# A change to a kernel

A Trainium2 kernel in Tile. Each change is traced through the code before it is run; then its result is given, and at the end why.

## The inputs

From the reference program:

~~~python
D_MODEL = 1024
BATCH = 1
SEQ = 2048
DEPTH = 1
CTX_LEN = 256
GRID_W = 64
D_INNER = 2 * D_MODEL
W_POOL = D_INNER // 2
W_SSD = D_INNER - W_POOL
POOL_WINDOWS = (2, 4, 8, 16)
N_POOL_GROUPS = len(POOL_WINDOWS)
POOL_GROUP_W = W_POOL // N_POOL_GROUPS
SSD_HEADDIM = 64
SSD_HEADS = W_SSD // SSD_HEADDIM
SSD_GROUPS = 4
SSD_HEADS_PER_GROUP = SSD_HEADS // SSD_GROUPS
D_STATE = 128
D_CONV = 4
CONV_LEFT = D_CONV // 2
CHUNK = 128
N_DIR = 2
GN = SSD_GROUPS * D_STATE
CONV_DIM = W_SSD + 2 * GN
OFF_POOL_Z = W_POOL
OFF_SSD_Z = 2 * W_POOL
OFF_XBC = 2 * W_POOL + W_SSD
OFF_DT = OFF_XBC + CONV_DIM
PROJ_DIM = OFF_DT + N_DIR * SSD_HEADS
EPS = 1e-6
kernel_name = "hybrid_pool_ssd_prefix_dit_block"
_first_inputs = setup_inputs
_narrow_inputs = setup_inputs
~~~

The reference program's inputs, by name, type and shape:

~~~text
x: float32 [1, 2048, 1024]
c: float32 [1, 1024]
ctx: float32 [1, 256, 1024]
c_ctx: float32 [1024]
norm_w: float32 [1, 1024]
w_ada: float32 [1, 1024, 3072]
b_ada: float32 [1, 3072]
w_in: float32 [1, 1024, 5152]
conv_w: float32 [1, 4, 2048]
conv_b: float32 [1, 2048]
a_log: float32 [1, 2, 16]
dt_bias: float32 [1, 2, 16]
d_skip: float32 [1, 16]
ssd_norm_w: float32 [1, 1024]
pool_w: float32 [1, 4, 256, 256]
pool_scale: float32 [1, 1024]
w_out: float32 [1, 2048, 1024]
final_norm_w: float32 [1024]
~~~

## The kernel

This version passes the check below. Parts that the changes do not touch are left out, as marked.

~~~python
from contextlib import ExitStack
import concourse.bass as bass
import concourse.tile as tile
from concourse import mybir
from concourse.masks import make_identity
from concourse._compat import with_exitstack
F32 = mybir.dt.float32
F32R = mybir.dt.float32r
AF = mybir.ActivationFunctionType
ALU = mybir.AluOpType
PSUM = bass.MemoryType.PSUM
DRAM = bass.MemoryType.DRAM
EPS = 1e-6
T = 2048
NCH = 16
NC2 = 18
WINDOWS = (2, 4, 8, 16)
@with_exitstack
def hybrid_block(ctx, tc, d, out):
    nc = tc.nc
    P = 128
    cpool = ctx.enter_context(tc.tile_pool(name="cpool", bufs=1))
    hmp = ctx.enter_context(tc.tile_pool(name="hmp", bufs=4))
    psum = ctx.enter_context(tc.tile_pool(name="psum", bufs=4, space=PSUM))
    drp = ctx.enter_context(tc.tile_pool(name="drp", bufs=1, space=DRAM))
    def slot(name, shape, dt):
        return hmp.tile(shape, dt, tag="slot", name=name)
    def pp(name):
        return psum.tile([P, 512], F32, tag="pp", name=name)
    def aux(name):
        return psum.tile([P, 512], F32, tag="aux", name=name)
    def const(name, shape, src=None, dt=F32, pool=None):
        t = (pool or cpool).tile(shape, dt, tag=name, bufs=1, name=name)
        if src is not None:
            nc.sync.dma_start(t, src)
        return t
    def dram(name, shape):
        return drp.tile(shape, F32, tag=name, name=name)
    def mm(o, l, r, start, stop):
        nc.tensor.matmul(o, l, r, start=start, stop=stop)
    s_xt = dram("s_xt", [NC2 * P, 1024])
# ... lines 42 to 54 left out
    rpool = rstack.enter_context(tc.tile_pool(name="rawp", bufs=2, side="right"))
    wpool = wstack.enter_context(tc.tile_pool(name="wpool", bufs=2, side="right"))
    dstack = ExitStack()
    dp = dstack.enter_context(tc.tile_pool(name="dtp", bufs=1, side="right"))
    cstack = ExitStack()
    cp = cstack.enter_context(tc.tile_pool(name="convp", bufs=3, side="right"))
    start = ExitStack()
    sp = start.enter_context(tc.tile_pool(name="startp", bufs=2))
    ccol = const("ccol", [P, 8, 2], d["ccol"])
    ident = const("ident", [P, P])
    make_identity(nc, ident)
    ones = sp.tile([P, P], F32, tag="ones", bufs=1, name="ones")
# ... lines 67 to 73 left out
    srow = sp.tile([P, 8, 32], F32, tag="srow", bufs=1, name="srow")
    nc.gpsimd.memset(srow, 0.0)
    def exp_table(after):
        with tc.issue_after(after.ins):
            nc.scalar.preload_act_table_set("natural_log_exp_and_others")
    exp_table(nc.scalar.activation(scol, ccol, AF.Silu))
    nc.vector.tensor_copy(srow[:, :, 0:2], scol)
    def rsqrt(pool, ms, n, nm):
        v = pool.tile([P, n], F32, tag="rv", name=f"rv{nm}")
        t = pool.tile([P, 2, n], F32, tag="rt", name=f"rt{nm}")
        *_, r = logrsqrt(pool, ms, v, t, n, nm, nc.vector)
        return r
    def logrsqrt(pool, ms, v, t, n, nm, eng):
        r = pool.tile([P, n], F32, tag="rr", name=f"rr{nm}")
# ... lines 88 to 95 left out
        nc.scalar.activation(r, r, AF.Exp, scale=-0.5)
# ... lines 97 to 103 left out
        eng.tensor_tensor(r, r, v, op=ALU.mult)
        yield r
    def diag(r, n, nm):
        dg = cp.tile([P, 512], F32, tag="cacc", name=f"dg{nm}")[:, 0:n * P]
        for j in range(n):
            nc.scalar.activation(dg[:, j * P:(j + 1) * P], ident, AF.Copy, scale=r[:, j:j + 1])
        return dg
    def ada_rows(ps, wa, k):
        for j in range(4):
            nc.tensor.matmul(ps[32 * j:32 * j + 32, :], srow[:, k, :], wa[:, j * 512:(j + 1) * 512],
                             start=k == 0, stop=k == 7, tile_position=(0, 32 * j), skip_group_check=True)
    class Tokens:
        def __init__(s, h, n, src, who, nm, raw=None, share=6):
            s.share = share
            s.h, s.n, s.src, s.who, s.nm, s.whole = h, n, src, who, nm, raw
        def load(s):
            nc.sync.dma_start(s.whole, s.src)
        def raw(s, k):
            if s.whole is not None:
                return s.whole[:, k, :]
            if k % 2 == 0:
                s.piece = rpool.tile([P, 2, s.n], F32, tag="wraw", name=f"raw_{s.nm}_{k}")
                nc.sync.dma_start(s.piece, s.src[:, k:k + 2, :])
            return s.piece[:, k % 2, :]
        def square(s, k):
            eng, first = (nc.gpsimd, 0) if k < s.share else (nc.vector, s.share)
            start = k == first
            sq = sp.tile([P, s.n], F32, tag=f"sqa{first > 0}" if start else "sq", bufs=1 if start else 2,
                         name=f"sq_{s.nm}_{k}")
            s.last = nc.scalar.activation(sq, s.raw(k), AF.Square, scale=1.0 / 32.0)
            if start:
                s.acc[first] = sq
            else:
                eng.tensor_tensor(s.acc[first], s.acc[first], sq, op=ALU.add)
        def squares(s):
            s.acc = {}
            order = (6, 7, 0, 1, 2, 3, 4, 5) if s.share == 6 else (4, 5, 0, 1, 6, 7, 2, 3)
            for k in order:
                s.square(k)
                yield
            nc.vector.tensor_tensor(s.acc[0], s.acc[0], s.acc[s.share], op=ALU.add)
        def mean(s):
            s.ms = aux(f"ms_{s.nm}")
            nt = s.n // P
            for j in range(nt):
                mm(s.ms[:, j:j + 1], s.acc[0][:, j * P:(j + 1) * P], ones[:, 0:1], True, True)
            v = sp.tile([P, nt], F32, tag="rv", name=f"rv{s.nm}")
            t = sp.tile([P, 2, nt], F32, tag="rt", name=f"rt{s.nm}")
            for r in logrsqrt(sp, s.ms[:, 0:nt], v, t, nt, s.nm, nc.vector if s.nm in ("c", "l0") else nc.gpsimd):
                yield
            s.dg = diag(r, nt, s.nm)
        def spread(s):
            s.pr = aux(f"rstd_{s.nm}")
            mm(s.pr[:, 0:s.n], ones, s.dg, True, True)
        def modulate(s):
            w = slice(s.who, s.who + 1)
            tts = []
            for k in range(10):
                if k < 8:
                    tt = sp.tile([P, s.n], F32, tag="tt", bufs=3, name=f"tt_{s.nm}_{k}")
# ... lines 164 to 171 left out
    def raw_weights(src, nm):
        raw = rpool.tile([P, 8, P], F32, tag="wraw", name=f"wraw_{nm}")
        nc.sync.dma_start(raw, src)
        return raw
    def split_weights(raw, nm, eng=nc.gpsimd):
        w = wpool.tile([P, 2, 8, P], F32R, tag="w", name=f"w_{nm}")
        nc.scalar.copy(w[:, 0], raw)
        eng.tensor_tensor(w[:, 1], raw, w[:, 0].bitcast(F32), op=ALU.subtract)
        return w
    def weights(src, nm):
        return split_weights(raw_weights(src, nm), nm)
    def project(ps, w, hm, between=None):
        for k in range(8):
            if between:
                between()
            mm(ps, w[:, 0, k, :], hm[:, 0, k, :], k == 0, False)
            mm(ps, w[:, 0, k, :], hm[:, 1, k, :], False, False)
            mm(ps, w[:, 1, k, :], hm[:, 0, k, :], False, k == 7)
    def project_dt(hm, n, c0, nm):
        ps = pp(f"pdt_{nm}")
        for k in range(8):
            mm(ps[:, 0:n], wd[:, k, :], hm[:, 0, k, :], k == 0, False)
            mm(ps[:, 0:n], wd[:, k, :], hm[:, 1, k, :], False, k == 7)
        yield
        dtc = sp.tile([64, 512], F32, tag="sq", name=f"dtc_{nm}")
        nc.scalar.copy(dtc[:, 0:n], ps[0:64, 0:n])
        yield
        pt = aux(f"pt_{nm}")
        for i in range(n // P):
            mm(pt[:, i * 32:(i + 1) * 32], dtc[:, i * P:(i + 1) * P], eye2, True, True)
        yield
        nc.vector.tensor_copy(dt_raw[:, c0:c0 + n // P, :].rearrange("p c h -> p (c h)"), pt[:, 0:n // 4])
    def conv_store(acc, u, ct, c0, n):
        if ct < 12:
            nc.vector.transpose(u[:, 0:n], acc)
            dst, col = (s_xt, ct * P) if ct < 8 else (s_bt, (ct - 8) * P)
            dst = dst[c0 * P:c0 * P + n, :].rearrange("(b j) c -> j b c", j=32)
            for a in range(4):
                nc.sync.dma_start(dst[:, :, col + 32 * a:col + 32 * a + 32],
                                  u[32 * a:32 * a + 32, 0:n].rearrange("j (b i) -> j b i", i=32))
        if ct >= 8:
            g, j = (ct - 8) % 4, (ct - 8) // 4
            nc.scalar.dma_start(s_bc[c0:c0 + n // P, g, :, j, :].rearrange("c p t -> p c t"),
                                acc.rearrange("p (c t) -> p c t", t=P))
    def conv(u, n, ct, c0):
        acc = cp.tile([P, 512], F32, tag="cacc", name=f"cacc_{ct}_{c0}")[:, 0:n]
        nc.scalar.activation(acc, u[:, 0:n], AF.Identity, scale=conv_w[:, ct, 0:1], bias=conv_b[:, ct:ct + 1])
        for k in range(1, 4):
            nc.vector.scalar_tensor_tensor(acc, u[:, k:k + n], conv_w[:, ct, k:k + 1], acc,
                                           op0=ALU.mult, op1=ALU.add)
        nc.scalar.activation(acc, acc, AF.Silu)
        conv_store(acc, u, ct, c0, n)
    class Columns:
        def __init__(s, ct):
            s.ct, s.u, s.ready, s.ps = ct, None, [], {}
        def spill(s, ps, c0, n):
            u = cp.tile([P, 516], F32, tag="u", bufs=5, name=f"us{s.ct}_{c0}")[:, 0:n]
            nc.scalar.copy(u, ps[:, 0:n])
            nc.sync.dma_start(s_raw[s.ct, :, c0:c0 + n], u)
        def recall(s, b):
            u = cp.tile([P, 516], F32, tag="u", bufs=5, name=f"ur{s.ct}_{b}")
            n = 256 if b == 4 else 512
            lo, hi = (0 if b in (0, 4) else 2), (0 if b in (3, 4) else 1)
            if not lo:
                nc.gpsimd.memset(u[:, 0:2], 0.0)
            if not hi:
                nc.gpsimd.memset(u[:, n + 2:n + 3], 0.0)
            nc.sync.dma_start(u[:, 2 - lo:n + 2 + hi], s_raw[s.ct, :, 512 * b - lo:512 * b + n + hi])
            conv(u, n, s.ct, 4 * b)
        def context(s):
            s.pc = pp(f"pc{s.ct}")
            project(s.pc[:, 0:256], s.w, hc)
        def context_out(s):
            u = cp.tile([P, 516], F32, tag="u", bufs=5, name=f"uc{s.ct}")
            nc.gpsimd.memset(u[:, 0:2], 0.0)
            nc.gpsimd.memset(u[:, 258:260], 0.0)
            nc.scalar.copy(u[:, 2:258], s.pc[:, 0:256])
            s.ready.append((u, 256, s.ct, 16))
        def block(s, b):
            s.ps[b] = pp(f"px{s.ct}_{b}")
            project(s.ps[b], s.w, hm[b])
        def block_out(s, b):
            u = cp.tile([P, 516], F32, tag="u", bufs=5, name=f"u{s.ct}_{b}")
            nc.scalar.copy(u[:, 2:514], s.ps[b])
            if b == 0:
                nc.gpsimd.memset(u[:, 0:2], 0.0)
            else:
                nc.gpsimd.tensor_copy(u[:, 0:2], s.u[:, 512:514])
                nc.gpsimd.tensor_copy(s.u[:, 514:515], u[:, 2:3])
                s.ready.append((s.u, 512, s.ct, 4 * (b - 1)))
            if b == 3:
                nc.gpsimd.memset(u[:, 514:515], 0.0)
                s.ready.append((u, 512, s.ct, 12))
            s.u = u
        def conv(s):
            while s.ready:
                conv(*s.ready.pop(0))
    hc = dp.tile([P, 2, 8, 256], F32R, tag="hc", name="hc")
    dt_raw = const("dt_raw", [P, NC2, 32], pool=dp)
    wd = sp.tile([P, 8, P], F32R, tag="wd", bufs=1, name="wd")
    ctxt = Tokens(hc, 256, d["ctxT"], 1, "c", wpool.tile([P, 8, 256], F32, tag="w", name="xc"))
# ... lines 273 to 275 left out
    def latent(b, raw=None):
        tok.append(Tokens(None, 512, d["xT"][b], 0, f"l{b}", raw, (4, 4, 6, 6)[b]))
        if raw is not None:
            tok[b].load()
    def latent_slot(b):
        tok[b].h = slot(f"hm{b}", [P, 2, 8, 512], F32R)
        hm.append(tok[b].h)
    xs = slot("xs", [P, 2, 8, 512], F32)
    maps_wl = [cp.tile([P, 516], F32, tag="u", bufs=5, name=f"wl{g}")[:, 0:512].rearrange("p (a b) -> p a b", a=2)
               for g in range(4)]
    def map_input(g):
        src = cu[:, 2048 * g:2048 * g + 2048] if g < 2 else xs[:, 1, 4 * g - 8:4 * g - 4].rearrange("p a b -> p (a b)")
        return src.rearrange("p (a b) -> p a b", a=2)
    def map_result(g):
        return cu[:, 2048 * (g ^ 2):2048 * (g ^ 2) + 2048].rearrange("p (k t) -> p k t", k=8)
    def map_load(g):
        nc.sync.dma_start(maps_wl[g], d["pool_w"][g])
        nc.sync.dma_start(map_input(g), d["w_uT"][g])
    def pool_map(g):
        for k in range(8):
            ps = pp(f"pw{g}_{k}")
            for a in range(2):
                mm(ps[:, 0:256], map_input(g)[:, a, k * P:(k + 1) * P], maps_wl[g][:, a, :], a == 0, a == 1)
            nc.scalar.copy(map_result(g)[:, k, :], ps[:, 0:256])
    def map_store(g):
        for a in range(2):
            nc.sync.dma_start(s_wp[2 * g + a], map_result(g)[:, :, a * P:(a + 1) * P])
    def load_ada(k):
        nc.sync.dma_start(ada[k // 4][:, k % 4, :], d["w_ada"][k * P:(k + 1) * P, 0:2048])
    cols = [Columns(ct) for ct in range(16)]
    map_load(0)
    latent(0, xs[:, 0])
    ctxt.load()
    map_load(1)
    norm_w = const("norm_w", [P, 8], d["norm_w"], pool=dp)
# ... lines 311 to 319 left out
    draw = cp.tile([P, 516], F32, tag="u", bufs=5, name="draw")[:, 0:256].rearrange("p (k h) -> p k h", k=8)
# ... lines 321 to 326 left out
    conv_b = const("conv_b", [P, 16], d["conv_b"], pool=dp)
    dtb_row = const("dtb_row", [P, 32], d["dt_bias"].broadcast_to([P, 32]), pool=dp)
    a_row = const("a_row", [P, 32], d["a_log"].broadcast_to([P, 32]), pool=dp)
    nc.vector.memset(wd.bitcast(F32), 0.0)
    pm = pp("pm")
    pool_map(0)
    squares = tok[0].squares()
    for _ in range(4):
        next(squares)
    def rows(*ks):
        for k in ks:
            ada_rows(pm, ada[k // 4][:, k % 4, :], k)
    for _ in squares:
        pass
    chain = tok[0].mean()
    next(chain)
    for _ in ctxt.squares():
        pass
    for _ in chain:
        pass
    pool_map(1)
    tok[0].spread()
    rows(0, 1)
    for _ in ctxt.mean():
# ... lines 351 to 356 left out
    rows(4, 5)
    ctxt.spread()
    cols[0].w = split_weights(raws[0], "x0")
    rows(6, 7)
    pmc = aux("pmc")
    mrow = sp.tile([P, 512], F32, tag="tt", bufs=3, name="mrow")
    nc.vector.tensor_copy(mrow, pm)
    for i in range(4):
        nc.tensor.transpose(pmc[:, i * P:(i + 1) * P], mrow[:, i * P:(i + 1) * P], ident)
    nc.vector.tensor_tensor(mod.rearrange("p (j i) w -> p j i w", i=4),
                            pmc.rearrange("p (i j w) -> p j i w", i=4, j=4)[:, :, :, 0:2],
                            b_mod.rearrange("p (j i) -> p j i", i=4).unsqueeze(3).broadcast_to([P, 4, 4, 2]),
                            op=ALU.add)
    nc.vector.scalar_tensor_tensor(acol, mod[:, 8:16, :], 1.0,
                                   norm_w.unsqueeze(2).broadcast_to([P, 8, 2]),
                                   op0=ALU.add, op1=ALU.mult)
    cols[1].w = split_weights(raws[1], "x1")
# ... lines 374 to 387 left out
    def ahead(*blocks):
        for b in blocks:
            yield from tok[b].squares()
            yield from tok[b].mean()
            tok[b].spread()
    for b in range(4):
        if b > 0:
# ... lines 395 to 418 left out
    tabs = ctx.enter_context(tc.tile_pool(name="tabs", bufs=1))
# ... lines 420 to 426 left out
    af_t = const("af_t", n4, pool=tabs)
    ee_t = const("ee_t", n4, pool=tabs)
    dec_t = const("dec_t", n4, pool=tabs)
    nrb_t = const("nrb_t", [P, NCH, 16], pool=tabs)
    def dt_tables():
        nc.vector.tensor_tensor(
            dt_t.rearrange("p d c h -> p c d h"), dt_raw.rearrange("p c (d h) -> p c d h", h=16),
            dtb_row.rearrange("p (d h) -> p d h", h=16).unsqueeze(1).broadcast_to([P, NC2, 2, 16]), op=ALU.add)
        u, z, q = ee_t, dec_t, af_t
        nc.vector.scalar_tensor_tensor(u, dt_t, -1.0, dt_t, op0=ALU.mult, op1=ALU.max)
        yield
        nc.scalar.activation(u, u, AF.Exp, scale=-1.0)
        nc.scalar.activation(a_row, a_row, AF.Exp)
        yield
        nc.vector.tensor_scalar(z, u, 2.0, None, op0=ALU.add)
# ... lines 442 to 449 left out
        nc.vector.scalar_tensor_tensor(dt_t, dt_t, 0.0, q, op0=ALU.max, op1=ALU.add)
        adt = ee_t
        nc.vector.tensor_scalar(a_row, a_row, -1.0, None, op0=ALU.mult)
        nc.vector.tensor_tensor(
            adt, dt_t, a_row.rearrange("p (d h) -> p d h", h=16).unsqueeze(2).broadcast_to(n4), op=ALU.mult)
        for s, tri in ((0, triU), (1, triL)):
            ps = aux(f"cum{s}")
            mm(ps[:, 0:288], tri, adt[:, s].rearrange("p c h -> p (c h)"), True, True)
            nc.vector.tensor_copy(af_t[:, s].rearrange("p c h -> p (c h)"), ps[:, 0:288])
        nc.sync.dma_start(s_af, af_t)
        nc.sync.dma_start(dec_t[:, 0], s_af[127:128, 0].broadcast_to([P, NC2, 16]))
        nc.sync.dma_start(dec_t[:, 1], s_af[0:1, 1].broadcast_to([P, NC2, 16]))
        nc.vector.tensor_scalar(nrb_t, af_t[:, 1, 0:NCH, :], -1.0, None, op0=ALU.mult)
        yield
        nc.scalar.activation(ee_t, af_t, AF.Exp)
        nc.scalar.activation(dec_t, dec_t, AF.Exp)
        for s in range(2):
            for a in range(2):
                pt = aux(f"rowt{s}{a}")
                nc.tensor.transpose(
                    pt[:, 0:P], af_t[:, s, 8 * a:8 * a + 8, :].rearrange("p c h -> p (c h)"), ident)
                rt = cp.tile([P, 516], F32, tag="u", bufs=5, name=f"rt{s}{a}")
                rt = rt[:, 0:P]
# ... lines 473 to 475 left out
    gp = gstack.enter_context(tc.tile_pool(name="gatep", bufs=1))
    gacc = gp.tile([P, 1024], F32, tag="gacc", name="gacc")
    def gate_row(k):
        wg = rpool.tile([P, 1024], F32, tag="wraw", name=f"wg{k}")
# ... lines 480 to 484 left out
        if k == 7:
            brow = rpool.tile([1, 1024], F32, tag="wraw", name="brow")
            nc.sync.dma_start(brow, d["b_g"])
            nc.vector.tensor_tensor(gacc[0:1, :], gacc[0:1, :], brow, op=ALU.add)
            for j in range(2):
                gb = aux(f"gb{j}")
                mm(gb, allone, gacc[:, 512 * j:512 * j + 512], True, True)
                nc.scalar.copy(gacc[:, 512 * j:512 * j + 512], gb)
    def prep(k):
        hi, lo = room[:, k % 2, 0, :], room[:, k % 2, 1, :]
        raw = lo.bitcast(F32)
        nc.sync.dma_start(raw, d["w_out"][k * P:(k + 1) * P, :])
        leave()
        nc.vector.scalar_tensor_tensor(raw, raw, rowscale[:, k:k + 1], gacc, op0=ALU.mult, op1=ALU.mult)
        nc.scalar.copy(hi, raw)
        nc.gpsimd.tensor_tensor(lo, raw, hi.bitcast(F32), op=ALU.subtract)
        done.append((s_wo[k], room[:, k % 2]))
    done = []
    def leave():
        for dst, w in done:
            nc.sync.dma_start(dst, w.bitcast(F32))
        done.clear()
# ... lines 507 to 509 left out
    for ct in range(2, 16):
# ... lines 511 to 518 left out
        elif ct == 12:
            room = dp.tile([P, 2, 8, 256], F32R, tag="hc", name="wos")
# ... lines 521 to 536 left out
    tabs2 = ctx.enter_context(tc.tile_pool(name="tabs2", bufs=1))
    dskip = const("dskip", [P, 16], d["d_skip"].broadcast_to([P, 16]), pool=tabs2)
    mcol = const("mcol", [P, 1], pool=tabs2)
    nc.vector.memset(mcol, 1.0 / 256.0)
    hst = const("hst", [P, 4, 256], pool=tabs2)
    def h4(t):
        return t.rearrange("p (h q) -> p h q", q=64)
    def decb(s, c, g):
        return dec_t[:, s, c, 4 * g:4 * g + 4].unsqueeze(2).broadcast_to([P, 4, 64])
    def sweep(bp):
        items = [(c, g) for g in range(4) for c in (16, 17)]
        items += [(c, g) for c in range(NCH - 1, -1, -1) for g in range(4)]
        hb, s0, held = {}, {}, []
        w_t = const("w_t", n4, pool=bp)
        for s, l in ((0, 127), (1, 0)):
            nc.sync.dma_start(w_t[:, s], s_af[l:l + 1, s].broadcast_to([P, NC2, 16]))
        nc.vector.tensor_tensor(w_t, w_t, af_t, op=ALU.subtract)
        yield
        with tc.issue_after(silus[-1].ins):
            nc.scalar.activation(w_t, w_t, AF.Exp)
        nc.vector.tensor_tensor(w_t, w_t, dt_t, op=ALU.mult)
        def fetch(c, g):
            xt = bp.tile([P, 256], F32, tag="xt", bufs=3, name=f"xt{c}_{g}")
            nc.sync.dma_start(xt, s_xt[c * P:c * P + P, 256 * g:256 * g + 256])
            bl = bp.tile([P, P], F32, tag="bl", bufs=3, name=f"bl{c}_{g}")
            nc.sync.dma_start(bl, s_bt[c * P:c * P + P, P * g:P * g + P])
            return xt, bl
        def first(c, g, xt, bl):
            bt = bp.tile([P, 2, P], F32R, tag="bt", name=f"bt{c}_{g}")
            nc.scalar.copy(bt[:, 0], bl)
            nc.vector.tensor_tensor(bt[:, 1], bl, bt[:, 0].bitcast(F32), op=ALU.subtract)
            xw = bp.tile([P, 2, 4, 64], F32, tag="xw", name=f"xw{c}_{g}")
            for s in range(2):
                nc.vector.tensor_tensor(
                    xw[:, s], h4(xt),
                    w_t[:, s, c, 4 * g:4 * g + 4].unsqueeze(2).broadcast_to([P, 4, 64]), op=ALU.mult)
            xw = xw.rearrange("p s h q -> p (s h q)")
            xh = bp.tile([P, 512], F32R, tag="xh", name=f"xh{c}_{g}")
            nc.scalar.copy(xh, xw)
            xr = bp.tile([P, 512], F32R, tag="xr", name=f"xr{c}_{g}")
            nc.gpsimd.tensor_tensor(xr, xw, xh.bitcast(F32), op=ALU.subtract)
            tk = bp.tile([P, 2, 256], F32, tag="tk", bufs=3, name=f"tkw{c}_{g}") if c < NCH else None
            if c < NCH:
                nc.gpsimd.tensor_tensor(h4(tk[:, 0, :]), h4(xt),
                                        dskip[:, 4 * g:4 * g + 4].unsqueeze(2).broadcast_to([P, 4, 64]), op=ALU.mult)
            return tk, bt, xh, xr
        def second(c, g, tk, bt, xh, xr):
            ps = aux(f"st{c}_{g}")
            mm(ps, bt[:, 0], xh, True, False)
            mm(ps, bt[:, 1], xh, False, False)
            mm(ps, bt[:, 0], xr, False, True)
            if c == 16:
                s0[g] = bp.tile([P, 512], F32, tag="xw", name=f"s0_{g}")
                nc.scalar.copy(s0[g], ps)
                return
            if c == 17:
                nc.vector.tensor_tensor(h4(hst[:, g]), h4(s0[g][:, 0:256]), decb(0, 17, g), op=ALU.mult)
                nc.vector.tensor_tensor(hst[:, g], hst[:, g], ps[:, 0:256], op=ALU.add)
                hb[g] = bp.tile([P, 256], F32, tag="hb", bufs=5, name=f"hb_{g}")
                nc.vector.tensor_tensor(h4(hb[g]), h4(ps[:, 256:512]), decb(1, 16, g), op=ALU.mult)
                nc.vector.tensor_tensor(hb[g], hb[g], s0[g][:, 256:512], op=ALU.add)
                return
            nc.scalar.copy(tk[:, 1, :], ps[:, 0:256])
            nc.scalar.dma_start(s_tok[c, g, :, 0:2, :], tk)
            nc.sync.dma_start(s_tok[c, g, :, 2, :], hb[g])
            if c > 0:
                nh = bp.tile([P, 256], F32, tag="hb", bufs=5, name=f"hb{c}_{g}")
# ... lines 604 to 606 left out
        fetched = [fetch(*items[0])]
        for k, it in enumerate(items):
            if k + 1 < len(items):
                fetched.append(fetch(*items[k + 1]))
# ... lines 611 to 616 left out
    def z_product(w, j, b, between=None):
        ps = pp(f"pz{j}_{b}")
        project(ps, w, hm[b], between)
        return ps
    def z_gate(t, ps, j, b):
        silu = nc.scalar.activation(t, ps, AF.Silu)
        nc.scalar.dma_start(s_bc[4 * b:4 * b + 4, j // 2, :, 2 + j % 2, :].rearrange("c p t -> p c t"),
                            t.rearrange("p (c t) -> p c t", t=P))
        return silu
    def z_block(ep, w, j, b, between=None):
        t = ep.tile([P, 512], F32, tag="ev", name=f"z{j}_{b}")
        return z_gate(t, z_product(w, j, b, between), j, b)
    with tc.tile_pool(name="sweepp", bufs=2) as bp, tc.tile_pool(name="evp", bufs=3) as ep:
# ... lines 630 to 632 left out
        def between():
            count[0] += 1
            if count[0] * len_sweep >= len_between * taken[0]:
                taken[0] += 1
                next(sw, None)
        upper = (2, 3)
        for j in range(8):
# ... lines 640 to 644 left out
            for src, dst, fn in ((d["w_zp"][j], s_zp, AF.Silu), (s_wp[j], s_v, AF.Copy)):
                w = weights(src, f"p{j}_{fn}")
                for i, b in enumerate(upper):
                    t = ep.tile([P, 512], F32, tag="ev", name=f"e{j}_{b}_{fn}")
# ... lines 649 to 655 left out
    ep = estack.enter_context(tc.tile_pool(name="evq", bufs=2, side="right"))
    lower = (0, 1)
    order = (6, 7, 4, 5, 2, 3, 0, 1)
    sources = []
    for i, j in enumerate(order):
        if i < 4:
            sources.append((d["w_z"][i], f"z{i}"))
# ... lines 663 to 665 left out
    def following():
        w = ahead.pop(0)
        if sources:
            ahead.append(weights(*sources.pop(0)))
        return w
    def box_pair(xp, j, inv):
        win = WINDOWS[j // 2]
        hw = win // 2
        va = xp.tile([P, 48, 64], F32, tag="va", bufs=2, name=f"va{j}")
        nc.gpsimd.memset(va[:, 0:hw, :], 0.0)
        nc.gpsimd.memset(va[:, 32 + hw:32 + win, :], 0.0)
        vf = va[:, hw:hw + 32, :]
        nc.sync.dma_start(vf[:, 16:32, :].rearrange("p r q -> p (r q)"), s_v[j])
# ... lines 679 to 683 left out
        zt = xp.tile([P, T], F32, tag="zt", name=f"zt{j}")
# ... lines 685 to 690 left out
        bufs = [bx[:, 0:3072], bx[:, 3072:6144]]
        cur = va
        n, step, which = 32 + win, 1, 0
        while step < win:
# ... lines 695 to 697 left out
            else:
                cw = 64 + win
                full = bufs[which][:, 0:32 * cw].rearrange("p (r q) -> p r q", q=cw)
                nc.gpsimd.memset(full[:, :, 0:hw], 0.0)
                nc.gpsimd.memset(full[:, :, 64 + hw:cw], 0.0)
                dst = full[:, :, hw:hw + 64]
                n = 32
# ... lines 705 to 725 left out
    wout = [slot("wout0", [P, 4, 2, 1024], F32R)]
    def prepare(k):
        nc.sync.dma_start(wout[k // 4][:, k % 4].bitcast(F32), s_wo[k])
    with tc.tile_pool(name="boxp", bufs=1) as xp:
        for i, j in enumerate(order):
            if j % 2 == 0:
                inv = bx[:, 6144:8192]
                nc.sync.dma_start(inv, d["inv"][j // 2:j // 2 + 1].broadcast_to([P, T]))
            if i < 4:
                w = following()
# ... lines 736 to 738 left out
            if i >= 4:
                prepare(i - 4)
    class Step:
        def __init__(s, c, g):
            s.c, s.g, s.nm, s.hs = c, g, f"{c}_{g}", slice(4 * g, 4 * g + 4)
        def load(s):
            c, g, nm, hs = s.c, s.g, s.nm, s.hs
            s.bc = lp.tile([P, 4, P], F32, tag="bc", bufs=3, name=f"bc{nm}")
            nc.sync.dma_start(s.bc, s_bc[c, g])
            s.e1 = lp.tile([P, 4, P], F32, tag="e1", name=f"e1{nm}")
            nc.sync.dma_start(s.e1, s_rows[0:1, c, hs, :].broadcast_to([P, 4, P]))
            s.e2 = lp.tile([P, 4, P], F32, tag="e2", name=f"e2{nm}")
            nc.sync.dma_start(s.e2, s_rows[1:2, c, hs, :].broadcast_to([P, 4, P]))
            s.tk = lp.tile([P, 2, 256], F32, tag="tk", bufs=3, name=f"tk{nm}")
            nc.sync.dma_start(s.tk[:, 0, :], s_xt[c * P:c * P + P, 256 * g:256 * g + 256])
            nc.sync.dma_start(s.tk[:, 1, :], s_tok[c, g, :, 0, :])
            s.st = lp.tile([P, 2, 256], F32, tag="st", name=f"st{nm}")
            nc.sync.dma_start(s.st, s_tok[c, g, :, 1:3, :])
        def load_pool(s):
            s.yl = yp_.tile([P, 2, P], F32, tag="yl", name=f"yl{s.nm}")
            nc.sync.dma_start(s.yl, s_yp[s.c, :, 2 * s.g:2 * s.g + 2, :])
        def exponents(s):
            for h in range(4):
                i = 4 * s.g + h
                nc.vector.scalar_tensor_tensor(s.e1[:, h, :], s.e1[:, h, :], af_t[:, 0, s.c, i:i + 1], s.e2[:, h, :],
                                               op0=ALU.subtract, op1=ALU.min)
        def shift(s):
            for h in range(4):
                nc.scalar.activation(s.e2[:, h, :], s.e2[:, h, :], AF.Identity,
                                     bias=nrb_t[:, s.c, 4 * s.g + h:4 * s.g + h + 1])
        def scores(s):
            s.pc = aux(f"cb{s.nm}")
            mm(s.pc[:, 0:P], s.bc[:, 0, :], s.bc[:, 1, :], True, True)
        def carried(s):
            g = s.g
            s.po = aux(f"yo{s.nm}")
            mm(s.po[:, 0:256], s.bc[:, 1, :], hst[:, g], True, True)
            mm(s.po[:, 256:512], s.bc[:, 1, :], s.st[:, 1, :], True, True)
        def mask(s):
            s.cbl = mp.tile([P, 2, P], F32, tag="cbl", bufs=1, name=f"cbl{s.nm}")
            nc.vector.tensor_tensor(s.cbl[:, 0, :], s.pc[:, 0:P], triU, op=ALU.mult)
            nc.vector.tensor_tensor(s.cbl[:, 1, :], s.pc[:, 0:P], triL, op=ALU.mult)
        def steps_mix(s):
            s.m = mp.tile([P, 4, P], F32, tag="m", name=f"m{s.nm}")
            for h in range(4):
                i = 4 * s.g + h
                nc.scalar.activation(s.m[:, h, :], s.cbl[:, 0, :], AF.Copy, scale=dt_t[:, 0, s.c, i:i + 1])
        def decay(s):
            nc.scalar.activation(s.e1, s.e1, AF.Exp)
        def mix(s):
            for h in range(4):
                i = 4 * s.g + h
                nc.vector.scalar_tensor_tensor(s.m[:, h, :], s.cbl[:, 1, :], dt_t[:, 1, s.c, i:i + 1], s.m[:, h, :],
                                               op0=ALU.mult, op1=ALU.add)
        def mix2(s):
            nc.vector.tensor_tensor(s.m, s.m, s.e1, op=ALU.mult)
        def from_states(s):
            c, hs, nm = s.c, s.hs, s.nm
            s.yt = mp.tile([P, 2, 256], F32, tag="yt", name=f"yt{nm}")
            nc.vector.tensor_tensor(s.yt.rearrange("p s (h q) -> p s h q", q=64),
                                    s.po.rearrange("p (s h q) -> p s h q", s=2, q=64),
                                    ee_t[:, :, c, hs].unsqueeze(3).broadcast_to([P, 2, 4, 64]), op=ALU.mult)
        def state(s):
            c, g = s.c, s.g
            if c < NCH - 1:
                nc.gpsimd.tensor_tensor(h4(hst[:, g]), h4(hst[:, g]), decb(0, c, g), op=ALU.mult)
                nc.gpsimd.tensor_tensor(hst[:, g], hst[:, g], s.st[:, 0, :], op=ALU.add)
        def split_hi(s, src, pool, tag, bufs):
            y = pool.tile([P, 2, 2, P], F32R, tag=tag, bufs=bufs, name=f"{tag}{s.nm}")
            nc.scalar.copy(y[:, 0], src)
            return y
        def split_lo(s, src, y):
            nc.gpsimd.tensor_tensor(y[:, 1], src, y[:, 0].bitcast(F32), op=ALU.subtract)
        def pool_hi(s):
            s.yp = s.split_hi(s.yl, kp if s.g % 2 else yp_, "yp", 1)
        def pool_lo(s):
            s.split_lo(s.yl, s.yp)
        def outputs(s):
            s.py = aux(f"y{s.nm}")
            for a in range(2):
                for k, src in enumerate((s.tk[:, 1, :], s.yt[:, 0, :], s.yt[:, 1, :])):
                    nc.tensor.matmul(s.py[:, a * P:(a + 1) * P], src[:, a * P:(a + 1) * P], ident,
                                     start=(a, k) == (0, 0), stop=False, is_transpose=True, skip_group_check=True)
            for a in range(2):
                o = s.py[:, a * P:(a + 1) * P]
                for i in range(2):
                    h = 2 * a + i
                    nc.tensor.matmul(o[64 * i:64 * i + 64, :], s.tk[:, 0, 64 * h:64 * h + 64], s.m[:, h, :],
                                     start=False, stop=True, skip_group_check=True)
        def gate(s):
            nm = s.nm
            s.yg = mp.tile([P, 2, P], F32, tag="yg", name=f"yg{nm}")
            nc.vector.tensor_tensor(s.yg, s.py[:, 0:256].rearrange("p (a t) -> p a t", a=2), s.bc[:, 2:4, :],
                                    op=ALU.mult)
        def squares(s):
            nm = s.nm
            s.sq = (dec_t, af_t)[s.g % 2][:, 1, 0:NCH, :].rearrange("p (a c) h -> p a (c h)", a=2)
            nc.scalar.activation(s.sq, s.yg, AF.Square)
        def square_sum(s):
            s.v = s.sq[:, 0, :]
            nc.vector.tensor_tensor(s.v, s.v, s.sq[:, 1, :], op=ALU.add)
        def norm_mm(s):
            s.pn = aux(f"n{s.nm}")
            mm(s.pn[:, P:P + 1], s.v, mcol, True, True)
        def norm1(s):
            v = kp.tile([P, 1], F32, tag="rv", name=f"rv{s.nm}")
            t = kp.tile([P, 2, 1], F32, tag="rt", name=f"rt{s.nm}")
            s.rs = logrsqrt(kp, s.pn[:, P:P + 1], v, t, 1, s.nm, nc.vector)
            next(s.rs)
        def norm2(s, _):
            s.r = next(s.rs)
        def diag(s):
            s.dg = kp.tile([P, P], F32, tag="dg", name=f"dg{s.nm}")
            nc.scalar.activation(s.dg, ident, AF.Copy, scale=s.r)
        def spread(s):
            mm(s.pn[:, 0:P], allone, s.dg, True, True)
        def scale(s):
            nc.vector.tensor_tensor(s.yg, s.yg, s.pn[:, 0:P].unsqueeze(1).broadcast_to([P, 2, P]), op=ALU.mult)
        def ssd_hi(s):
            s.ys = s.split_hi(s.yg, kp, "ys", 2)
        def ssd_lo(s):
            s.split_lo(s.yg, s.ys)
        def out(s, half, i):
            outproj(s, half, i)
    pos, xrs, stats_, held = {}, {}, {}, []
    def outproj(s, half, i):
        c, g = s.c, s.g
        if (half, g, i) == (0, 0, 0):
            pos[c] = [pp(f"po{c}_{j}") for j in range(2)]
        y = s.ys if half else s.yp
        js = [slice(512 * j, 512 * j + 512) for j in range(2)]
        def rows(y, g, i, j):
            wo = wout[2 * half + g // 2][:, 2 * (g % 2) + i]
            mm(pos[c][j], y[:, 0, i, :], wo[:, 0, js[j]], (half, g, i) == (0, 0, 0), False)
            mm(pos[c][j], y[:, 0, i, :], wo[:, 1, js[j]], False, False)
            mm(pos[c][j], y[:, 1, i, :], wo[:, 0, js[j]], False, (half, g, i) == (1, 3, 1))
        if c < NCH - 1 or half == 0 or g < 2:
            for j in range(2):
# ... lines 877 to 886 left out
    def residual(c, j, m):
        xr, po, w = xrs[c], pos[c], 1024 // m
        js, k = slice(w * j, w * j + w), w * j % 512
        nc.vector.tensor_tensor(xr[:, js], xr[:, js], po[w * j // 512][:, k:k + w], op=ALU.add)
    def squared(c, j, m):
        po, w = pos[c], 1024 // m
        if j == 0:
            stats_[c] = wp2.tile([P, 4], F32, tag="st", name=f"st{c}")[:, 0:m]
        k = w * j % 512
        nc.scalar.activation(po[w * j // 512][:, k:k + w], xrs[c][:, w * j:w * j + w], AF.Square, scale=1.0 / 32.0,
                             accum_out=stats_[c][:, j:j + 1])
    def final(c):
# ... lines 899 to 906 left out
        v = wp2.tile([P, 1], F32, tag="rv", name=f"rvf{c}")
        t = wp2.tile([P, 2, 1], F32, tag="rt", name=f"rtf{c}")
# ... lines 909 to 925 left out
    lp = ctx.enter_context(tc.tile_pool(name="loadp", bufs=2))
    mp = ctx.enter_context(tc.tile_pool(name="mixp", bufs=2))
    wout.append(slot("wout1", [P, 4, 2, 1024], F32R))
    done = set()
    def do(i, *what):
        if 0 <= i < n and (i, what) not in done:
            done.add((i, what))
            getattr(steps[i], what[0])(*what[1:])
    for i in (4, 5):
        w = following()
        for b in lower:
            z_block(ep, w, i, b)
        if i == 4:
            prepare(i)
    estack.close()
    yp_ = ctx.enter_context(tc.tile_pool(name="poolp", bufs=2))
    ws = [following() for _ in range(2)]
    def z_tail(ps, j, b):
        t = lp.tile([P, 4, P], F32, tag="e2", name=f"z{j}_{b}")
        return z_gate(t.rearrange("p c t -> p (c t)"), ps, j, b)
    ORDER = (
        ("f1", 0, None),
        ("norm1", 1, ('norm1',)),
        ("out00", 2, ('out', 0, 0)),
        ("f5", 0, None),
        ("mix2", 0, ('mix2',)),
        ("ln", 1, ('norm2', 0)),
        ("f6", 0, None),
        ("shift", -1, ('shift',)),
        ("from_states", 0, ('from_states',)),
        ("radd", 1, ('norm2', 1)),
        ("f8", 0, None),
        ("scores", -1, ('scores',)),
        ("rexp", 1, ('norm2', 2)),
        ("ssd_lo", 2, ('ssd_lo',)),
        ("newt", 1, ('norm2', 3)),
        ("diag", 1, ('diag',)),
        ("f0", 0, None),
        ("out10", 3, ('out', 1, 0)),
        ("state", 0, ('state',)),
        ("mask", -1, ('mask',)),
        ("outputs", 0, ('outputs',)),
        ("exponents", -1, ('exponents',)),
        ("steps_mix", -1, ('steps_mix',)),
        ("out01", 2, ('out', 0, 1)),
        ("decay", -1, ('decay',)),
        ("carried", -1, ('carried',)),
        ("f2", 0, None),
        ("pool_hi", 0, ('pool_hi',)),
        ("gate", 0, ('gate',)),
        ("mix", -1, ('mix',)),
        ("f4", 0, None),
        ("rb", 1, ('spread',)),
        ("scale", 1, ('scale',)),
        ("squares", 0, ('squares',)),
        ("square_sum", 0, ('square_sum',)),
        ("out11", 3, ('out', 1, 1)),
        ("f3", 0, None),
        ("f7", 0, None),
        ("norm_mm", 0, ('norm_mm',)),
        ("f9", 0, None),
        ("ssd_hi", 1, ('ssd_hi',)),
        ("pool_lo", 0, ('pool_lo',)),
    )
    ends = []
    def advance(e):
        e[1] = next(e[0], None)
        if e[1] is None:
            ends.remove(e)
    def logs():
        nc.scalar.preload_act_table_set("natural_log_exp_and_others")
    zps = {}
    def z(j, b):
        zps[j, b] = z_product(ws[j - 6], j, b)
    def zg(j, b):
        z_tail(zps[j, b], j, b)
    def work():
        nonlocal kp
        wstack.close()
        kp = ctx.enter_context(tc.tile_pool(name="workp", bufs=2))
    def more():
        wout.append(slot(f"wout{len(wout)}", [P, 4, 2, 1024], F32R))
    kp = None
    other = {f.__name__: f for f in (prepare, z, zg, logs, work, more)}
    RAMP = """
    0:load prepare/5 1:load 0:scores 0:carried 0:shift 0:mask 0:exponents 1:shift 0:steps_mix
    logs 0:decay z/6/0 1:scores 1:carried zg/6/0 z/7/0 0:mix 0:from_states prepare/6
    0:mix2 1:mask 1:exponents 2:load 1:steps_mix 1:decay zg/7/0 2:scores 2:carried more
    1:from_states 1:mix 0:outputs z/6/1 prepare/7 0:load_pool
    0:gate 2:mask 1:mix2 prepare/8 1:load_pool 0:squares 2:shift
    2:steps_mix 0:square_sum 2:exponents 1:outputs 0:norm_mm z/7/1 more work zg/6/1
    0:state 3:load 2:from_states 1:gate 0:pool_hi 1:squares zg/7/1 logs 0:norm1
    1:square_sum 0:norm2/0 1:pool_hi 2:decay 2:mix 0:pool_lo 1:pool_lo 3:scores 1:norm_mm 0:out/0/0
    0:out/0/1 1:norm1 0:norm2/1 0:norm2/2 0:norm2/3 0:diag 0:spread 2:mix2 3:mask 2:outputs 1:out/0/0 0:scale 3:carried 1:out/0/1
    0:ssd_hi 3:shift 2:state 0:ssd_lo 1:state 2:gate 3:steps_mix 2:squares 2:square_sum 3:exponents 2:norm_mm
    1:norm2/0
    """
    with tc.manual_schedule():
        for p in RAMP.split():
            i, *what = p.split(":")
            name, *args = (what or [i])[0].split("/")
            args = [int(x) for x in args]
            if what:
                do(int(i), name, *args)
            else:
                other[name](*args)
    for k in range(9, 16):
        prepare(k)
    rstack.close()
    wp2 = ctx.enter_context(tc.tile_pool(name="outp", bufs=2, side="right"))
    fw = wp2.tile([P, 1024], F32, tag="fw", bufs=1, name="fw")
    nc.sync.dma_start(fw, d["final_norm_w"].broadcast_to([P, 1024]))
    with tc.manual_schedule():
        for t in range(-1, n + 12):
            do(t + 1, "load")
            do(t, "load_pool")
            c, k = divmod(t - 6, 4)
            if k == 0 and 0 <= c < NCH:
                xrs[c] = wp2.tile([P, 1024], F32, tag="xr", name=f"xr{c}")
                nc.sync.dma_start(xrs[c], d["x"][c * P:(c + 1) * P, :])
            for name, lag, what in ORDER:
                i = t - lag
                if what:
                    do(i, *what)
                for e in ends:
                    if e[1] == name:
                        advance(e)
                        break
                if what == ("out", 1, 1) and 0 <= i < n and steps[i].g == 3:
                    ends.append([final(steps[i].c), None])
                    advance(ends[-1])
        assert not ends
def kernel(**inputs):
    import numpy as np
# ... lines 1060 to 1063 left out
    def col(a, n):
        return a.reshape(n, 128).T
    def wtiles(w):
        return w.reshape(8, 128, -1, 128).transpose(2, 1, 0, 3)
# ... lines 1068 to 1070 left out
        def count(n):
            t = np.arange(n)
            return np.clip(t + win - win // 2, 0, n) - np.clip(t - win // 2, 0, n)
# ... lines 1074 to 1101 left out
    }
    nc = bacc.Bacc("TRN2", target_bir_lowering=False, num_devices=1)
    feed, aps = {}, {}
    for k, a in arrays.items():
        a = np.ascontiguousarray(a)
        feed[f"in_{k}_dram"] = a
        aps[k] = nc.dram_tensor(f"in_{k}_dram", a.shape, mybir.dt.from_np(a.dtype), kind="ExternalInput").ap()
    out = nc.dram_tensor("out_0_dram", (1, 2048, 1024), F32, kind="ExternalOutput").ap()
    with tile.TileContext(nc, schedule_with_timeline_sim=True) as tc:
        hybrid_block(tc, aps, out)
    r = run_bass_kernel_spmd(nc, [feed], core_ids=[0])
    return r.results[0]["out_0_dram"]
~~~

## The check

Each version is built for the chip and then run in the instruction-level simulator with its race detector on. The run must end, and the outputs must be finite and agree with the reference within bounds. A version can fail by a data race, a semaphore race, a deadlock, NaN or inf, wrong values, a read of memory that it has not written, or a refusal by the build. The simulator fills memory that was never written with NaN and refuses most reads of bytes that still belong to an earlier tile. Tile gives a tile its slot at its first write; tiles of one tag take their slots in the order in which the code first writes them, while other ready work may be reordered; a deadlock over slots is found when the kernel is built.

## Change 1, to the kernel above

~~~diff
--- before.py
+++ after.py
@@ -762,6 +762,10 @@
                 i = 4 * s.g + h
                 nc.vector.scalar_tensor_tensor(s.e1[:, h, :], s.e1[:, h, :], af_t[:, 0, s.c, i:i + 1], s.e2[:, h, :],
                                                op0=ALU.subtract, op1=ALU.min)
+        def ends(s):
+            s.cw = mp.tile([P, 2, 4, P], F32, tag="cw", bufs=1, name=f"cw{s.nm}")
+            nc.scalar.activation(s.cw[:, 0], s.e1, AF.Exp)
+            nc.scalar.activation(s.cw[:, 1], s.e2, AF.Exp)
         def shift(s):
             for h in range(4):
                 nc.scalar.activation(s.e2[:, h, :], s.e2[:, h, :], AF.Identity,
@@ -769,11 +773,6 @@
         def scores(s):
             s.pc = aux(f"cb{s.nm}")
             mm(s.pc[:, 0:P], s.bc[:, 0, :], s.bc[:, 1, :], True, True)
-        def carried(s):
-            g = s.g
-            s.po = aux(f"yo{s.nm}")
-            mm(s.po[:, 0:256], s.bc[:, 1, :], hst[:, g], True, True)
-            mm(s.po[:, 256:512], s.bc[:, 1, :], s.st[:, 1, :], True, True)
         def mask(s):
             s.cbl = mp.tile([P, 2, P], F32, tag="cbl", bufs=1, name=f"cbl{s.nm}")
             nc.vector.tensor_tensor(s.cbl[:, 0, :], s.pc[:, 0:P], triU, op=ALU.mult)
@@ -793,11 +792,8 @@
         def mix2(s):
             nc.vector.tensor_tensor(s.m, s.m, s.e1, op=ALU.mult)
         def from_states(s):
-            c, hs, nm = s.c, s.hs, s.nm
-            s.yt = mp.tile([P, 2, 256], F32, tag="yt", name=f"yt{nm}")
-            nc.vector.tensor_tensor(s.yt.rearrange("p s (h q) -> p s h q", q=64),
-                                    s.po.rearrange("p (s h q) -> p s h q", s=2, q=64),
-                                    ee_t[:, :, c, hs].unsqueeze(3).broadcast_to([P, 2, 4, 64]), op=ALU.mult)
+            for k, eng in enumerate((nc.vector, nc.gpsimd)):
+                eng.tensor_tensor(s.cw[:, k], s.cw[:, k], s.bc[:, 1:2, :].broadcast_to([P, 4, P]), op=ALU.mult)
         def state(s):
             c, g = s.c, s.g
             if c < NCH - 1:
@@ -816,15 +812,16 @@
         def outputs(s):
             s.py = aux(f"y{s.nm}")
             for a in range(2):
-                for k, src in enumerate((s.tk[:, 1, :], s.yt[:, 0, :], s.yt[:, 1, :])):
-                    nc.tensor.matmul(s.py[:, a * P:(a + 1) * P], src[:, a * P:(a + 1) * P], ident,
-                                     start=(a, k) == (0, 0), stop=False, is_transpose=True, skip_group_check=True)
+                nc.tensor.matmul(s.py[:, a * P:(a + 1) * P], s.tk[:, 1, a * P:(a + 1) * P], ident,
+                                 start=a == 0, stop=False, is_transpose=True, skip_group_check=True)
             for a in range(2):
                 o = s.py[:, a * P:(a + 1) * P]
-                for i in range(2):
-                    h = 2 * a + i
-                    nc.tensor.matmul(o[64 * i:64 * i + 64, :], s.tk[:, 0, 64 * h:64 * h + 64], s.m[:, h, :],
-                                     start=False, stop=True, skip_group_check=True)
+                for k, (x, y) in enumerate(((hst[:, s.g], s.cw[:, 0]), (s.st[:, 1, :], s.cw[:, 1]),
+                                            (s.tk[:, 0, :], s.m))):
+                    for i in range(2):
+                        h = 2 * a + i
+                        nc.tensor.matmul(o[64 * i:64 * i + 64, :], x[:, 64 * h:64 * h + 64], y[:, h, :],
+                                         start=False, stop=k == 2, skip_group_check=True)
         def gate(s):
             nm = s.nm
             s.yg = mp.tile([P, 2, P], F32, tag="yg", name=f"yg{nm}")
@@ -951,7 +948,6 @@
         ("mix2", 0, ('mix2',)),
         ("ln", 1, ('norm2', 0)),
         ("f6", 0, None),
-        ("shift", -1, ('shift',)),
         ("from_states", 0, ('from_states',)),
         ("radd", 1, ('norm2', 1)),
         ("f8", 0, None),
@@ -962,23 +958,24 @@
         ("diag", 1, ('diag',)),
         ("f0", 0, None),
         ("out10", 3, ('out', 1, 0)),
-        ("state", 0, ('state',)),
         ("mask", -1, ('mask',)),
         ("outputs", 0, ('outputs',)),
-        ("exponents", -1, ('exponents',)),
+        ("state", 0, ('state',)),
         ("steps_mix", -1, ('steps_mix',)),
         ("out01", 2, ('out', 0, 1)),
-        ("decay", -1, ('decay',)),
-        ("carried", -1, ('carried',)),
+        ("ends", -1, ('ends',)),
+        ("gate", 0, ('gate',)),
+        ("mix", -1, ('mix',)),
+        ("squares", 0, ('squares',)),
+        ("square_sum", 0, ('square_sum',)),
+        ("shift", -1, ('shift',)),
         ("f2", 0, None),
         ("pool_hi", 0, ('pool_hi',)),
-        ("gate", 0, ('gate',)),
-        ("mix", -1, ('mix',)),
+        ("exponents", -1, ('exponents',)),
         ("f4", 0, None),
         ("rb", 1, ('spread',)),
         ("scale", 1, ('scale',)),
-        ("squares", 0, ('squares',)),
-        ("square_sum", 0, ('square_sum',)),
+        ("decay", -1, ('decay',)),
         ("out11", 3, ('out', 1, 1)),
         ("f3", 0, None),
         ("f7", 0, None),
@@ -1008,17 +1005,17 @@
     kp = None
     other = {f.__name__: f for f in (prepare, z, zg, logs, work, more)}
     RAMP = """
-    0:load prepare/5 1:load 0:scores 0:carried 0:shift 0:mask 0:exponents 1:shift 0:steps_mix
-    logs 0:decay z/6/0 1:scores 1:carried zg/6/0 z/7/0 0:mix 0:from_states prepare/6
-    0:mix2 1:mask 1:exponents 2:load 1:steps_mix 1:decay zg/7/0 2:scores 2:carried more
-    1:from_states 1:mix 0:outputs z/6/1 prepare/7 0:load_pool
-    0:gate 2:mask 1:mix2 prepare/8 1:load_pool 0:squares 2:shift
-    2:steps_mix 0:square_sum 2:exponents 1:outputs 0:norm_mm z/7/1 more work zg/6/1
-    0:state 3:load 2:from_states 1:gate 0:pool_hi 1:squares zg/7/1 logs 0:norm1
+    0:load prepare/5 1:load 0:scores 0:ends 0:shift 0:mask 0:exponents 0:steps_mix
+    logs 0:decay z/6/0 1:scores zg/6/0 z/7/0 0:mix 0:from_states prepare/6
+    0:mix2 1:mask 2:load 2:scores more
+    0:outputs 0:state 0:load_pool 1:steps_mix 1:ends 0:gate 1:shift 1:exponents 1:decay zg/7/0 logs 1:mix 1:from_states
+    z/6/1 prepare/7 1:mix2 0:squares prepare/8 1:load_pool
+    0:square_sum 1:outputs 1:state 0:norm_mm z/7/1 more work 2:mask 2:steps_mix 2:ends
+    1:gate 3:load 2:shift 2:exponents 2:from_states 0:pool_hi 1:squares 0:norm1
     1:square_sum 0:norm2/0 1:pool_hi 2:decay 2:mix 0:pool_lo 1:pool_lo 3:scores 1:norm_mm 0:out/0/0
-    0:out/0/1 1:norm1 0:norm2/1 0:norm2/2 0:norm2/3 0:diag 0:spread 2:mix2 3:mask 2:outputs 1:out/0/0 0:scale 3:carried 1:out/0/1
-    0:ssd_hi 3:shift 2:state 0:ssd_lo 1:state 2:gate 3:steps_mix 2:squares 2:square_sum 3:exponents 2:norm_mm
-    1:norm2/0
+    0:out/0/1 1:norm1 0:norm2/1 0:norm2/2 0:norm2/3 0:diag 0:spread 2:mix2 3:mask 2:outputs 2:state 1:out/0/0 0:scale 1:out/0/1
+    0:ssd_hi 3:steps_mix 3:ends 0:ssd_lo 2:gate 3:shift 2:squares 2:square_sum 3:exponents zg/6/1 zg/7/1 2:norm_mm
+    logs 1:norm2/0
     """
     with tc.manual_schedule():
         for p in RAMP.split():
~~~

### Trace

1. The diff, hunk by hunk.
- New `ends`: writes `s.cw`, a [P,2,4,P] F32 tile in `mp`, tag "cw", bufs=1; reads `s.e1` and `s.e2`.
- `carried` removed: aux tile `yo` goes, and with it the reads of `hst` and `s.st[:, 1]` at lag -1.
- `from_states`: tag "yt" goes; `cw[:, 0]` (vector) and `cw[:, 1]` (gpsimd) are multiplied in place by `bc[:, 1:2]`.
- `outputs`: one transpose per half instead of three; then 12 matmuls with operands from `hst`, `st`, `tk`, `cw` and `m`.
- ORDER: `state` after `outputs`; `ends` added; `carried` gone; `gate`, `mix`, `squares`, `square_sum` earlier; `shift`, `exponents`, `decay` later.
- RAMP: rearranged, with `zg/6/1` and `zg/7/1` in its last lines.

2. Algebra. The old code gave out[t, q] = sum_n C[n,t] hst[n,q], times `ee_t` = exp(`af_t`), and then transposed it. The new one has lhsT `hst[:, 64h:64h+64]` [n,64] and rhs `cw[:, 0, h, :]` [n,t], so it gives [q,t] directly. Does `cw` hold exp(af at t)? `exponents` forms `e1 - af_t[:, 0, ...]` per source partition, and `shift` adds `nrb_t`, which is -`af_t[:, 1]`. The loaded rows are therefore the af rows over t. They come from transposes of `af_t[:, s, ...]`; the lines that store them are left out. On the printed use, exp(raw row) equals the old `ee_t` factor, and the factor depends only on t and head, so moving it onto C is exact algebra. The backward half pairs `st[:, 1]` with `cw[:, 1]`, as `carried` paired it with `ee_t` s=1.

3. Are the rows still raw when `ends` reads them? In ORDER, `ends` precedes `shift` and `exponents`, all at lag -1. RAMP has `0:ends 0:shift`, `1:ends 0:gate 1:shift`, `2:ends` before `2:shift` on the next line, and `3:ends` before `3:shift`. All four are in order. `decay` follows `exponents` each time.

4. Legality. `bc[:, 1:2, :].broadcast_to([P, 4, P])` is [P,1,P] widened to match `cw[:, k]`. Gpsimd touches only SBUF here. Both vector inputs start at partition 0. All matmul operands are F32, with 128 output columns and M=64 at start partitions 0 and 64, as the old `m` matmuls had.

5. Written bits of `py`. The transpose a=0 has start=True, which clears the bank over all four quadrants and sets columns 0-127. The transpose a=1 has start=False and finds clear bits in 128-255, so it overwrites and sets them. The Trainium skill's PSUM page says an fp32 transpose does set the bits. All 12 matmuls use start=False and add, h=0,1 into columns 0-127 and h=2,3 into 128-255. No element receives its first write from an adding matmul over stale data, and no later start clears the bank.

6. Does `state` overwrite `hst` before the new, later reader? `outputs` reads `hst[:, s.g]`. ORDER puts `outputs` 0 before `state` 0; RAMP has `0:outputs 0:state`, `1:outputs 1:state`, `2:outputs 2:state`. Step 3 runs both at t=3 in ORDER. Step 4 (c=1, g=0) reads after state of step 0. At c=15 `state` does nothing. The recurrence is intact.

7. The single `cw` slot. `ends(i+1)` must follow the last read in `outputs(i)`. ORDER: `outputs` at lag 0 precedes `ends` at lag -1. RAMP: `0:outputs` then `1:ends`; `1:outputs` then `2:ends`; `2:outputs` a line before `3:ends`. ACT waits on PE, and `outputs(i)` needs nothing later from ACT: steps_mix, decay and ends of i are already issued. Bytes: cw 1 x 4096 replaces yt 2 x 2048, growth 0.

8. `st` has two slots. `2:load` comes before `0:outputs` and `0:state`, so `st_2` on the sync queue waits for both. Is there a cycle? PE before `0:outputs` holds `2:scores`, which needs `bc_2`, queued ahead of `st_2` and with a third slot. `e1_2` needs `0:mix2`, printed earlier; `e2_2` needs the z6/0 store, whose silu is on line 2. `0:outputs` needs `cw_0`, `m_0`, `tk_0`, all from step 0. No cycle. `st_3` needs step 1's outputs and state, which depend on loads already queued.

9. The `e2` slots, order e2_0, e2_1, z6/0, e2_2, z7/0, e2_3, z6/1, z7/1: z6/0 takes slot A after `0:exponents`, e2_2 A after the store, z7/0 B after `1:exponents` (same RAMP line, earlier), e2_3 B after the store, z6/1 A after `2:exponents`, z7/1 B after `3:exponents`, which stands before it. e2_4 is loaded at t=3. Closed for all eight. `e1_3` needs `1:mix2`, on line 5, ahead of `3:load`.

10. PSUM tag "pp", four banks, with the z gates now late. z6/0 and z7/0 are released by line 4. z6/1, z7/1, po0_0, po0_1 are then live together from `0:out/0/0`: exactly four. The next pair, po1, comes from `out/0/0` of step 4 at t=6, after `zg/6/1` and `zg/7/1`. It fits. Tag "aux": cb0, cb1, cb2, y0 fill four; y1 follows `0:mask`, n0 follows `1:mask`. Around line 9 n0, n1, cb3 and y2 are at most four, and cb3 is released by `3:mask` before `2:outputs`. n2 follows `2:gate`.

11. Do the late z stores miss a reader? `z_gate` writes `s_bc[4b:4b+4, j//2]`; b=1, j=6,7 covers chunks 4-7, g=3, first read by step 19. Chunks 0-3, g=3 need zg/6/0 and zg/7/0, on lines 2 and 4, ahead of `3:load` on line 7.

12. Other one- and two-slot tags. `cbl`: `0:mix` before `1:mask`, `1:mix` before `2:mask`, `2:mix` before `3:mask`. `yg`: `0:ssd_lo` stands right before `2:gate`, and in ORDER `ssd_lo` lag 2 is ahead of `gate`. `bc_3` needs `0:gate`, line 4. `squares` writes `dec_t[:, 1]` or `af_t[:, 1]`; the live readers use `dec_t[:, 0]`, `af_t[:, 0]` and the copy `nrb_t`. Two steps apart, the same scratch is reused only after `norm_mm`.

13. RAMP leftovers in the main loop. Step 3 lacks only `mix` and `decay` at lag -1; both run at t=2, before `mix2` at t=3. `work` precedes `0:norm1`. Both calls of `more` precede the `prepare` that indexes their slots: prepare/8 follows the first, 9-15 the second. `z/7/1` precedes `work`, so the w tiles are still open.

14. Activation tables. `0:ends` uses Exp before `logs`, and `1:ends` follows Silu of zg/6/0. The scalar page says the back end puts a load before every activation that needs one, and `sweep` already runs Exp behind silus without an explicit preload. Only time is at stake. Are the labels `final` waits on kept? Its body is partly left out; all f0-f9 entries stay, in their old relative order. The method name `ends` lives in the class and does not touch the list `ends`.

15. Weighing. No printed line gives a failure. The riskiest new access is PE's late read of `hst` in `outputs` against `state`'s write, closed by `outputs` preceding `state` in ORDER and in every RAMP line; next is the single `cw` slot, closed in step 7. The residual risk lies in the unseen store of `s_rows` and in labels inside `final`. The forecast is that the version passes.

Verdict before the run: it passes the check (chance of passing: 88 in 100).

### Result

The version passed the check. It also gave the right result on a Trainium2 chip.

## Why change 1 passed

A near version deadlocked:

~~~text
DeadlockException: Deadlock detected!
Tile z7_0_9059 (needed by I-9060, InstActivation from kernel.py::622) is waiting for a slot of tag 'e2' of pool 'loadp' (bufs=2); all of that tag's slots are held by e20_1_8952, e20_2_9052.
Tile wout3_9185 (needed by I-9347, InstDMACopy from kernel.py::728) is waiting for a slot of tag 'slot' of pool 'hmp' (bufs=4); all of that tag's slots are held by hm1_750, wout0_7490, wout1_8801, wout2_9064.
Tile yl0_2_9359 (needed by I-9360, InstDMACopy from kernel.py::759) is waiting for a slot of tag 'yl' of pool 'poolp' (bufs=2); all of that tag's slots are held by yl0_0_9082, yl0_1_9138.
[cut]
~~~

From that version to this one:

~~~diff
--- before.py
+++ after.py
@@ -1008,13 +1008,13 @@
     0:load prepare/5 1:load 0:scores 0:ends 0:shift 0:mask 0:exponents 0:steps_mix
     logs 0:decay z/6/0 1:scores zg/6/0 z/7/0 0:mix 0:from_states prepare/6
-    0:mix2 1:mask 2:load zg/7/0 2:scores more
-    0:outputs 0:state 0:load_pool 1:steps_mix 1:ends 0:gate 1:shift 1:exponents 1:decay 1:mix 1:from_states
+    0:mix2 1:mask 2:load 2:scores more
+    0:outputs 0:state 0:load_pool 1:steps_mix 1:ends 0:gate 1:shift 1:exponents 1:decay zg/7/0 logs 1:mix 1:from_states
     z/6/1 prepare/7 1:mix2 0:squares prepare/8 1:load_pool
-    0:square_sum 1:outputs 1:state 0:norm_mm z/7/1 more work zg/6/1 2:mask 2:steps_mix 2:ends
-    1:gate 3:load 2:shift 2:exponents 2:from_states 0:pool_hi 1:squares zg/7/1 logs 0:norm1
+    0:square_sum 1:outputs 1:state 0:norm_mm z/7/1 more work 2:mask 2:steps_mix 2:ends
+    1:gate 3:load 2:shift 2:exponents 2:from_states 0:pool_hi 1:squares 0:norm1
     1:square_sum 0:norm2/0 1:pool_hi 2:decay 2:mix 0:pool_lo 1:pool_lo 3:scores 1:norm_mm 0:out/0/0
     0:out/0/1 1:norm1 0:norm2/1 0:norm2/2 0:norm2/3 0:diag 0:spread 2:mix2 3:mask 2:outputs 2:state 1:out/0/0 0:scale 1:out/0/1
-    0:ssd_hi 3:steps_mix 3:ends 0:ssd_lo 2:gate 3:shift 2:squares 2:square_sum 3:exponents 2:norm_mm
-    1:norm2/0
+    0:ssd_hi 3:steps_mix 3:ends 0:ssd_lo 2:gate 3:shift 2:squares 2:square_sum 3:exponents zg/6/1 zg/7/1 2:norm_mm
+    logs 1:norm2/0
     """
     with tc.manual_schedule():
~~~

The change could most easily have broken at the two `e2` slots of `loadp`, which `z_tail` shares with the row loads. Their order of first writes is e2 of steps 0 and 1, z6/0, e2 of step 2, z7/0. So z7/0 needs the slot of step 1's `e2`, whose last reader is `exponents`. The old RAMP ran `1:shift` and `1:exponents` before `zg/7/0`. The change moves them behind `0:outputs`, since `1:ends` must read the raw rows first and needs the single `cw` slot. The line that keeps it right is `1:ends 0:gate 1:shift 1:exponents 1:decay zg/7/0`.

The near version issued `2:load zg/7/0` a line before `1:shift`. Its message shows `z7_0_9059`, an InstActivation, waiting for an `e2` slot while `e20_1_8952` and `e20_2_9052` hold both. `1:shift` runs on the same scalar engine under `manual_schedule`, behind that Silu, and `exponents` needs its result, so the slot never frees. The waits of `wout3_9185` and `yl0_2_9359` are likely downstream. The rule comes from the code and the message: in a hand-ordered schedule, a write that waits for a slot must follow, in its engine's order, whatever work on that engine the slot's release needs.

`zg/6/1` stood before both `3:load` and `2:exponents` in the near version; there it could have taken the slot that z7/0's store frees, so it need not have met the same cycle (not run). It now follows `3:exponents`.

The trace in hindsight. The forecast was right. Step 9 decided it: it lists the `e2` tiles in order of first write and closes z7/0 with "B after `1:exponents` (same RAMP line, earlier)", which is exactly the order that the near version lacked. Recounted, its eight tiles, the `cw` bytes of step 7, the four `pp` banks of step 10 and step 19 in step 11 all hold. Step 15 ranks the `hst` read and the `cw` slot above the `e2` slots; the near run shows which one broke. Steps 2 and 14 rested partly on left-out lines, the `s_rows` store and the body of `final`. The pass and the correct chip result settle both doubts for this program.

To carry over. When a hand-ordered schedule moves a tile's last reader later, list the first writes of every tile sharing its tag, and check that each write waiting for a slot stands behind the work that frees it on its own engine.
